# A change to a kernel

A Trainium2 kernel in raw Bass for eight cores. Each change is traced through the code before it is run; then its result is given, and at the end why.

## The inputs

From the reference program:

~~~python
D_MODEL = 1024
BATCH = 4
SEQ = 8192
DEPTH = 1
DEC_BATCH = 16
DEC_SEQ = 64
PAST_LEN = 1024
CHUNK = 64
POOL_WINDOWS = (2, 4, 8, 16)
N_POOL_GROUPS = len(POOL_WINDOWS)
POOL_WIDTH = D_MODEL // 2
POOL_GROUP_DIM = POOL_WIDTH // N_POOL_GROUPS
POOL_HIST = max(POOL_WINDOWS) - 1
GMLP_CHUNK = 128
N_GMLP_HEADS = 4
GMLP_WIDTH = D_MODEL - POOL_WIDTH
GMLP_HEAD_DIM = GMLP_WIDTH // N_GMLP_HEADS
MIX_WIDTH = POOL_WIDTH + GMLP_WIDTH
IN_WIDTH = POOL_WIDTH + 2 * GMLP_WIDTH
D_FF = 4 * D_MODEL
EPS = 1e-6
kernel_name = "hymba_pool_gmlp_stream_step"
def setup_inputs(seed: int = 0) -> dict:
    key = jax.random.key(seed)
    ks = jax.random.split(key, 16)
    f32 = jnp.float32
    nrm = lambda k, s, sc: jax.random.normal(k, s, f32) * sc
    return {
        "x_prompt": nrm(ks[0], (BATCH, SEQ, D_MODEL), 1.0),
        "x_sample": nrm(ks[1], (DEC_BATCH, DEC_SEQ, D_MODEL), 1.0),
        "state_pool": nrm(ks[2], (DEPTH, DEC_BATCH, POOL_HIST, POOL_WIDTH), 1.0),
        "norm1_g": 1.0 + nrm(ks[3], (DEPTH, D_MODEL), 0.02),
        "w_in": nrm(ks[4], (DEPTH, D_MODEL, IN_WIDTH), D_MODEL ** -0.5),
        "pool_w": nrm(ks[5], (DEPTH, N_POOL_GROUPS, POOL_GROUP_DIM, POOL_GROUP_DIM), POOL_GROUP_DIM ** -0.5),
        "pool_scale": 1.0 + nrm(ks[6], (DEPTH, POOL_WIDTH), 0.1),
        "gmlp_ws": nrm(ks[7], (DEPTH, N_GMLP_HEADS, GMLP_CHUNK, GMLP_CHUNK), GMLP_CHUNK ** -0.5),
        "gmlp_b": 1.0 + nrm(ks[8], (DEPTH, N_GMLP_HEADS, GMLP_CHUNK), 0.1),
        "w_out": nrm(ks[9], (DEPTH, MIX_WIDTH, D_MODEL), MIX_WIDTH ** -0.5),
        "norm2_g": 1.0 + nrm(ks[10], (DEPTH, D_MODEL), 0.02),
        "w_up": nrm(ks[11], (DEPTH, D_MODEL, D_FF), D_MODEL ** -0.5),
        "w_down": nrm(ks[12], (DEPTH, D_FF, D_MODEL), D_FF ** -0.5),
        "normf_g": 1.0 + nrm(ks[13], (D_MODEL,), 0.02),
    }
~~~

## The kernel

This version passes the check below. Parts that the changes do not touch are left out, as marked.

~~~python
import contextlib
import numpy as np
import concourse.bass as bass
import concourse.mybir as mybir
from concourse.bass_utils import run_bass_kernel_spmd
F32 = mybir.dt.float32
BF16 = mybir.dt.bfloat16
AF = mybir.ActivationFunctionType
ALU = mybir.AluOpType
NCORES = 8
D = 1024
NT = 3
NS = 11
TOK = NT * 128
NTILES = NT * NS
AW = 432
NRING = 5
NXB = 3
EPS = 1e-6
POOL_W = (2, 4, 8, 16)
ENGS = ("pe", "act", "dve", "pool", "sp")
class Chan:
    def __init__(self, name, inc):
        self.name, self.inc, self.count, self.sem = name, inc, 0, None
class Ev:
    __slots__ = ("chan", "val")
    def __init__(self, chan, val):
        self.chan, self.val = chan, val
class Prog:
    def __init__(self):
        self.ops = {e: [] for e in ENGS}
        self.chans = {}
        self.lastw = {}
        self.readers = {}
        self.engchan = {e: self.chan("c_" + e, 1) for e in ENGS}
    def chan(self, name, inc=16):
        if name not in self.chans:
            self.chans[name] = Chan(name, inc)
        return self.chans[name]
    def add(self, eng, fn, reads=(), writes=(), dma=None, after=()):
        waits = [self.lastw[k] for k in after]
        for r in reads:
            w = self.lastw.get(r)
            if w is not None:
                waits.append(w)
        for wr in writes:
            w = self.lastw.get(wr)
            if w is not None:
                waits.append(w)
            waits.extend(self.readers.get(wr, ()))
        ch = self.engchan[eng] if dma is None else self.chan(dma, 16)
        ch.count += ch.inc
        ev = Ev(ch, ch.count)
        for r in reads:
            self.readers.setdefault(r, []).append(ev)
        for wr in writes:
            self.lastw[wr] = ev
            self.readers[wr] = []
        self.ops[eng].append((fn, waits, ch))
        return ev
    def emit(self, nc, es, final_waits=()):
        for ch in self.chans.values():
            ch.sem = es.enter_context(nc.semaphore(ch.name))
        block = es.enter_context(nc.Block())
        prog = self
        def run(engname, e, final=False):
            waited = {}
            pe_ch = prog.engchan["pe"]
# ... lines 69 to 86 left out
        def _(e):
            run("pe", e)
        @block.scalar
        def _(e):
            run("act", e)
        @block.vector
        def _(e):
            run("dve", e)
        @block.gpsimd
        def _(e):
            run("pool", e)
        @block.sync
        def _(e):
            run("sp", e, final=True)
def build_nc():
    nc = bass.Bass("TRN2", target_bir_lowering=False)
    def din(name, shape, dt=F32):
        return nc.dram_tensor(name, list(shape), dt, kind="ExternalInput").ap()
    def dout(name, shape, dt=F32):
        return nc.dram_tensor(name, list(shape), dt, kind="ExternalOutput").ap()
    xall = din("xall", [NTILES * 128, D])
    xh = din("xh", [16, D])
    rows = din("rows", [1, 2 * D + 512])
    hist = din("hist", [128, 4, 2, 15])
    w_au = din("w_au", [128, 8, 8, 128])
    w_v = din("w_v", [128, 8, 512])
    w_out = din("w_out", [2, 128, 8, 512])
    w_mlp = din("w_mlp", [16, 128, 8, 512])
    pool_w = din("pool_w", [128, 4, 128])
    pool_scale = din("pool_scale", [128, 4])
    gmlp_ws = din("gmlp_ws", [128, 4, 128])
    invc = din("invc", [128, 64])
    gf = din("normf_g", [D])
    yall = dout("yall", [NTILES * 128, D])
    spp = dout("spp", [128, 4, 15])
    sps = dout("sps", [128, 2, 4, 15])
    vs = dout("vs", [128, 512])
    scr = nc.dram_tensor("scr", [16, 128, 8, 512], BF16, kind="Internal").ap()
    P = Prog()
    with contextlib.ExitStack() as es:
        def sb(name, shape, dt):
            return es.enter_context(nc.sbuf_tensor(name, list(shape), dt))
        X = [sb(f"X{b}", [128, NT, D], F32) for b in range(NXB)]
        HB = [sb(f"HB{j}", [128, D], BF16) for j in range(3)]
        HT = sb("HT", [128, 8, 16 + TOK], BF16)
        H2T = sb("H2T", [128, 8, TOK], BF16)
        A = sb("A", [128, 4, AW], F32)
        PQ = [sb(f"PQ{j}", [128, AW], F32) for j in range(2)]
        T16 = sb("T16", [128, 16], F32)
        DT = sb("DT", [128, 4, TOK], BF16)
        UT = sb("UT", [128, 4, TOK], BF16)
        V = sb("V", [128, NT, 512], BF16)
        MIXT = sb("MIXT", [128, 4, TOK], BF16)
        PWF = sb("PWF", [128, 4, 128], F32)
        ST = sb("ST", [128, 32, TOK], BF16)
        VF = X[2][:, 0, 512:1024]
        H2T1 = ST[:, 16:24, :]
        ROWS = ST[0:1, 12:18, :].rearrange("p a t -> p (a t)").bitcast(F32)
        XH = X[2][0:16, 0, :]
        V1 = ST[:, 4:8, :].rearrange("p a t -> p (a t)").rearrange("p (n c) -> p n c", c=512)
        WAU = sb("WAU", [128, 8, 8, 128], BF16)
        WV = sb("WV", [128, 8, 512], BF16)
        WOUT = sb("WOUT", [128, 2, 8, 512], BF16)
        RINGS = sb("RING", [128, NRING, 8, 512], BF16)
        RING = [RINGS[:, s] for s in range(NRING)]
        RFLAT = RINGS[:].rearrange("p s k c -> p (s k c)").bitcast(F32)
# ... lines 153 to 155 left out
        GFB = sb("GFB", [128, D], F32)
        JUNK = sb("JUNK", [128, D], BF16)
        ONE1 = sb("ONE1", [1, 128], F32)
        IDB = sb("IDB", [128, 128], BF16)
        POOLW = sb("POOLW", [128, 4, 128], BF16)
        PSC = sb("PSC", [128, 4], F32)
        INVC = sb("INVC", [128, 64], F32)
        WSMT = sb("WSMT", [128, 4, 128], BF16)
        WSMTS = sb("WSMTS", [128, 4, 128], BF16)
        BB = sb("BB", [128, 4, 128], F32)
        GT = [sb(f"GT{j}", [128, TOK], F32) for j in range(1)]
        HSA = sb("HSA", [128, 4, 2, 15], F32)
        assert (NS - 1) % NXB != 2 and (NS - 2) % NXB != 2
        SS = {k: sb("SS" + k, [128, 4], F32) for k in ("1", "2", "f")}
        RS = {k: sb("RS" + k, [128, 4], F32) for k in ("1", "2", "f")}
        SSE = sb("SSE", [128, 4], F32)
        NEGH = sb("NEGH", [128, 4], F32)
        RT = sb("RT", [128, 4], F32)
        ps = es.enter_context(nc.psum_tensor("ps", [128, 8, 512], F32))
# ... lines 175 to 177 left out
        B0.HT, B0.ho, B0.HTk = HT, 16, [("HT", n) for n in range(NT)]
        B0.A, B0.DT, B0.UT, B0.V, B0.MIXT = A, DT, UT, V, MIXT
# ... lines 180 to 182 left out
        B1.HT, B1.ho, B1.HTk = H2T, 0, [("H2T", n) for n in range(NT)]
        B1.A, B1.DT, B1.UT, B1.V, B1.MIXT = A1, ST[:, 8:12, :], ST[:, 0:4, :], V1, ST[:, 28:32, :]
# ... lines 185 to 187 left out
        def bufs(i):
            return B1 if i == 1 else B0
        def bank(i):
            return ps[:, i, :]
        def bankbf(i):
            return ps[:, i, :].bitcast(BF16)
        front_banks = [0, 1, 2, 3, 4, 5, 6, 7]
        up_banks = [3, 4, 0, 1, 2]
        st = {"wide": True, "front": 0, "up": 0, "hb": 0, "ring": 0, "gt": 0}
        def next_front():
            b = front_banks[st["front"] % len(front_banks)] if st["wide"] else 5 + st["front"] % 3
            st["front"] += 1
            return b
        def next_up():
            b = up_banks[st["up"] % len(up_banks)]
            st["up"] += 1
            return b
        def next_hb():
            j = st["hb"] % 3
            st["hb"] += 1
            return j
        add = P.add
# ... lines 210 to 216 left out
        add("pool", lambda e: e.affine_select(out=IDB[:], in_=IDB[:], compare_op=ALU.not_equal, fill=1.0, base=0,
                                              pattern=[[-1, 128]], channel_multiplier=1),
            writes=["IDB"])
        ROWk = [("ST", j) for j in range(12, 18)]
        add("act", lambda e: e.dma_start(out=ROWS[:, 0:D], in_=rows[:, 0:D]), writes=ROWk, dma="su1")
        add("act", lambda e: e.dma_start(out=XH, in_=xh[:, :]), writes=[("X", 2, 0)], dma="su2")
        add("act", lambda e: e.activation(out=JUNK[:, 0:4], in_=WSMTS[:, 0, 0:4], func=AF.Gelu_apprx_tanh),
            reads=["WSMTS"], writes=["JUNK"])
        def load_x(b, gate=(), n0=0, n1=NT):
            for n in range(n0, n1):
                t = b * NT + n
                add("sp", lambda e, n=n, t=t: e.dma_start(out=X[b][:, n, :], in_=xall[t * 128:(t + 1) * 128, :]),
                    after=gate, writes=[("X", b, n)], dma=f"xld{b}sp_{n}")
        def gen_L(i, q="pool"):
            b = i % NXB
            for n in range(NT):
                t = i * NT + n
                add(q, lambda e, b=b, n=n, t=t: e.dma_start(out=X[b][:, n, :], in_=xall[t * 128:(t + 1) * 128, :]),
                    writes=[("X", b, n)], dma=f"xld{b}_{n}{q}")
        load_x(0)
        for n in range(NT):
            load_x(1, [("X", 0, n)], n, n + 1)
        add("sp", lambda e: e.dma_start(out=INVC[:], in_=invc[:, :]), writes=["INVC"], dma="su6")
        add("sp", lambda e: e.dma_start(out=PSC[:], in_=pool_scale[:, :]), writes=["PSC"], dma="su5")
        def load_mid():
            gate = [("WAU", 4)]
            add("sp", lambda e: e.dma_start(out=PWF[:], in_=pool_w[:, :, :]), after=gate, writes=["PWF"], dma="su7")
            add("sp", lambda e: e.dma_start(out=BB[:].rearrange("p g c -> p (g c)"),
                                            in_=rows[0, 2 * D:2 * D + 512].partition_broadcast(128)),
                after=gate, writes=[("BB", 0)], dma="su3")
            add("sp", lambda e: e.dma_start(out=G2B[:], in_=rows[0, D:2 * D].partition_broadcast(128)),
                after=gate, writes=G2k, dma="su10")
        def gen_foldw():
            for g in range(4):
                add("dve", lambda e, g=g: e.tensor_scalar(out=POOLW[:, g, :], in0=PWF[:, g, :], scalar1=PSC[:, g:g + 1],
                                                          scalar2=None, op0=ALU.mult),
                    reads=["PWF", "PSC"], writes=["POOLW"])
        def load_wau(m0, m1, gate=()):
            add("pool", lambda e: e.dma_start(out=WAU[:, m0:m1], in_=w_au[:, m0:m1]),
                after=gate, writes=[("WAU", m) for m in range(m0, m1)], dma=f"wau{m0}")
        def load_rest():
            for j in range(2):
                add("pool", lambda e, j=j: e.dma_start(out=WV[:, 4 * j:4 * j + 4], in_=w_v[:, 4 * j:4 * j + 4]),
                    writes=[("WV", j)], dma=f"wv{j}")
                if j == 0:
                    add("pool", lambda e: e.dma_start(out=WSMT[0:64], in_=gmlp_ws[0:64]), writes=[("WSMT", 0)], dma="su8a")
                    add("pool", lambda e: e.dma_start(out=WSMT[64:128, :, 64:128], in_=gmlp_ws[64:128, :, 64:128]),
                        writes=[("WSMT", 1)], dma="su8b")
            for j in range(2):
                add("pool", lambda e, j=j: e.dma_start(out=WOUT[:, j], in_=w_out[j]),
                    writes=[("WOUT", j)] + [("WOUTp", j, g) for g in range(4)], dma=f"wout{j}")
        def gen_setup_late():
            for h in range(2):
                add("pool", lambda e, h=h: e.dma_start(out=WSMTS[h * 64:(h + 1) * 64, :, h * 64:(h + 1) * 64],
                                                       in_=gmlp_ws[0:64, :, 0:64]),
                    reads=["WSMTS"], writes=[("WSMTSd", h)], dma=f"su9_{h}")
            add("sp", lambda e: e.dma_start(out=GFB[:], in_=gf.partition_broadcast(128)), writes=["GFB"], dma="su4")
            add("sp", lambda e: e.dma_start(out=HSA[:], in_=hist[:, :, :, :]), writes=["HSA"], dma="hs")
        def norm_square(kind, j, ap, res, np_=128):
            add("act", lambda e, ap=ap, j=j: e.activation(out=JUNK[0:np_, 0:ap.shape[-1]], in_=ap, func=AF.Square,
                                                         scale=1.0 / 32, accum_out=SS[kind][0:np_, j:j + 1]),
                reads=list(res), writes=[("SSc", kind, j), "JUNK"])
        def norm_rs(kind, j0, j1, np_=128):
            js = range(j0, j1)
            R = RS[kind][0:np_, j0:j1]
            add("pool", lambda e: e.tensor_scalar(out=R, in0=SS[kind][0:np_, j0:j1], scalar1=EPS, scalar2=None, op0=ALU.add),
                reads=[("SSc", kind, j) for j in js], writes=[("RS", kind, j) for j in js])
            norm_pow(kind, j0, j1, np_)
        def norm_pow(kind, j0, j1, np_=128):
            R = RS[kind][0:np_, j0:j1]
            add("pool", lambda e: e.tensor_tensor(out=R, in0=R, in1=NEGH[0:np_, j0:j1], op=ALU.pow),
                reads=["NEGH"], writes=[("RS", kind, j) for j in range(j0, j1)])
        def norm_stats(kind, srcs, squares_done=False):
            if not squares_done:
                for j, (ap, res) in enumerate(srcs):
                    norm_square(kind, j, ap, res)
            norm_rs(kind, 0, len(srcs))
        def norm_apply(kind, j, ap, res, gb, gbres):
            hb = next_hb()
            add("dve", lambda e: e.scalar_tensor_tensor(out=HB[hb][:], in0=ap, scalar=RS[kind][:, j:j + 1], in1=gb[:],
                                                        op0=ALU.mult, op1=ALU.mult),
                reads=list(res) + [("RS", kind, j)] + gbres, writes=[("HB", hb)])
            return hb
        def norm_T(hb, dstT, dst_res, ncol0, np_=128):
            fb = next_front()
            src, res = (HB[hb], [("HB", hb)]) if isinstance(hb, int) else hb
            def tr(e):
                for k in range(8):
                    i_ = e.transpose(out=bankbf(fb)[:, k * 128:k * 128 + np_], in_=src[0:np_, k * 128:(k + 1) * 128],
                                     identity=IDB[0:np_, 0:np_])
                return i_
            add("pe", tr, reads=res + ["IDB"], writes=[("BANK", fb)])
            add("act", lambda e: e.activation(out=dstT[:, :, ncol0:ncol0 + np_],
                                              in_=bankbf(fb)[:, 0:1024].rearrange("p (k t) -> p k t", t=128)[:, :, 0:np_],
                                              func=AF.Copy),
                writes=[("BANK", fb)] + (dst_res if isinstance(dst_res, list) else [dst_res]))
        def norm_T_dma(hb, dstT, dst_res, ncol0, ch):
            add("sp", lambda e: e.dma_start_transpose(out=dstT[:, :, ncol0:ncol0 + 128], in_=HB[hb][:]),
                reads=[("HB", hb)], writes=[dst_res], dma=ch)
        def segs(i):
            if i == NS - 1:
                return [(16, 0, 256), (288, 256, 64), (368, 320, 64)]
            return [(16, 0, TOK)]
        hbs = {}
        G1k, G2k = ([(k, 0), (k, 512)] for k in ("G1B", "G2B"))
        fin = []
        fin_y = {}
        W0 = 16 + TOK
        HBH = DT[:].rearrange("p g t -> p (g t)")[0:16, 0:D]
        DTall = [("DT", g) for g in range(4)]
        def gen_warm(cnt):
            fb = 7
            rhs = WSMTS[:].rearrange("p g c -> p (g c)")
            def mm(e):
                for _ in range(cnt):
                    i_ = e.matmul(bank(fb)[:, :], lhsT=WSMTS[:, 0, :], rhs=rhs, start=True, stop=True)
                return i_
            add("pe", mm, reads=["WSMTS"], writes=[("BANK", fb)])
        def gen_rows(c0, c1):
            dst = [(G1B, "G1B", 0), (G1B, "G1B", 512)]
            ev = []
            for c in range(c0, c1):
                fb = next_front()
                t, k, o = dst[c]
                add("pe", lambda e, fb=fb, c=c: e.matmul(bank(fb)[:, :], lhsT=ONE1[:], rhs=ROWS[:, c * 512:(c + 1) * 512],
                                                        start=True, stop=True),
                    reads=["ONE1"] + ROWk, writes=[("BANK", fb)])
                ev.append(lambda fb=fb, t=t, k=k, o=o: add("dve", lambda e: e.tensor_copy(out=t[:, o:o + 512], in_=bank(fb)[:, :]),
                                                           writes=[("BANK", fb), (k, o)]))
            return ev
        def first_sq(s, n):
            norm_square("12"[s], n, X[s][:, n, :], [("X", s, n)])
        def first_apply(s, n):
            hbs.setdefault(("1", s), []).append(norm_apply("12"[s], n, X[s][:, n, :], [("X", s, n)], G1B, G1k))
        def gen_N1_elem(i):
            b = i % NXB
            srcs = [(X[b][:, n, :], [("X", b, n)]) for n in range(NT)]
            norm_stats("1", srcs)
            hbs[("1", i)] = [norm_apply("1", n, X[b][:, n, :], [("X", b, n)], G1B, G1k) for n in range(NT)]
        def gen_N1_T(i, n0=0, n1=NT):
            for n in range(n0, n1):
                if i > 3:
                    norm_T_dma(hbs[("1", i)][n], HT, ("HT", n), 16 + n * 128, f"tr1_{n}")
                else:
                    B = bufs(i)
                    norm_T(hbs[("1", i)][n], B.HT, B.HTk[n], B.ho + n * 128)
        def gen_WI_au(i, m0=0, m1=8):
            sg = segs(i)
            B = bufs(i)
            ho = B.ho
            for m in range(m0, m1):
                fb = next_front()
                h0 = 0 if (i == 0 and m < 4) else 16
                def mm(e, m=m, fb=fb, h0=h0):
                    for k in range(8):
                        i_ = e.matmul(bank(fb)[:, h0:16 + TOK], lhsT=WAU[:, m, k, :], rhs=B.HT[:, k, ho - 16 + h0:ho + TOK],
                                      start=(k == 0), stop=(k == 7))
                    return i_
                add("pe", mm, reads=B.HTk + ([("HT", NT)] if h0 == 0 else []) + [("WAU", m)], writes=[("BANK", fb)])
                if h0 == 0:
                    add("act", lambda e, m=m, fb=fb: e.activation(out=A[:, m, 0:W0], in_=bank(fb)[:, 0:W0], func=AF.Copy),
                        writes=[("BANK", fb), ("A", m), ("Ah", m)])
                elif m < 4:
                    for (acol, tok0, ln) in sg:
                        add("act", lambda e, m=m, fb=fb, acol=acol, tok0=tok0, ln=ln: e.activation(
                            out=B.A[:, m, acol:acol + ln], in_=bank(fb)[:, 16 + tok0:16 + tok0 + ln], func=AF.Copy),
                            writes=[("BANK", fb), B.Ak(m)])
                else:
                    add("act", lambda e, m=m, fb=fb: e.activation(out=B.UT[:, m - 4, :], in_=bank(fb)[:, 16:16 + TOK],
                                                                  func=AF.Gelu_apprx_tanh),
                        writes=[("BANK", fb), B.UTk(m - 4)])
        def gen_WI_v(i, n0=0, n1=NT):
            B = bufs(i)
            for n in range(n0, n1):
                fb = next_front()
                is_sample = (i * NT + n == NTILES - 1)
                def mm(e, n=n, fb=fb):
                    for k in range(8):
                        i_ = e.matmul(bank(fb)[:, :], lhsT=B.HT[:, k, B.ho + n * 128:B.ho + (n + 1) * 128], rhs=WV[:, k, :],
                                      start=(k == 0), stop=(k == 7))
                    return i_
                add("pe", mm, reads=[B.HTk[n], ("WV", 0), ("WV", 1)], writes=[("BANK", fb)])
                if not is_sample:
                    add("act", lambda e, n=n, fb=fb: e.activation(out=B.V[:, n, :], in_=bank(fb)[:, :],
                                                                  func=AF.Gelu_apprx_tanh),
                        writes=[("BANK", fb)] + B.Vk(n))
                else:
                    add("act", lambda e, n=n, fb=fb: e.activation(out=VF, in_=bank(fb)[:, :],
                                                                  func=AF.Gelu_apprx_tanh),
                        writes=[("BANK", fb), ("X", 2, 0)])
                    add("dve", lambda e, n=n: e.tensor_copy(out=V[:, n, :], in_=VF), reads=[("X", 2, 0)], writes=[("V", n)])
                    fin.append(add("pool", lambda e: e.dma_start(out=vs[:, :], in_=VF), reads=[("X", 2, 0)], dma="o_vs"))
        def gen_PL(i):
            sg = segs(i)
            B = bufs(i)
            W = AW if i == NS - 1 else 16 + TOK
            if i == NS - 1:
                for s in range(2):
                    c0 = 272 + 80 * s
                    add("dve", lambda e, s=s, c0=c0: e.tensor_copy(out=A[:, :, c0 + 1:c0 + 16], in_=HSA[:, :, s, :]),
                        reads=["HSA"], writes=[("A", g) for g in range(4)])
                Aall = [("A", g) for g in range(4)]
                fin.append(add("sp", lambda e: e.dma_start(out=spp[:, :, :], in_=A[:, :, 257:272]), reads=Aall, dma="o_spp"))
                for s in range(2):
                    c0 = 337 + 80 * s
                    fin.append(add("sp", lambda e, s=s, c0=c0: e.dma_start(out=sps[:, s], in_=A[:, :, c0:c0 + 15]),
                                   reads=Aall, dma=f"o_sps{s}"))
            for g in range(4):
                src = B.A[:, g, :]
                src_res = [B.Ak(g), B.Ahk(g)]
                cur = None
                sh = 1
                for lvl in range(g + 1):
                    dstj = lvl % 2
                    dst = PQ[dstj]
                    lo = 2 * sh - 1
                    if lvl == 0:
                        i0, i1 = src[:, lo:W], src[:, lo - sh:W - sh]
                        rd = src_res
                    else:
                        i0, i1 = cur[:, lo:W], cur[:, lo - sh:W - sh]
                        rd = [("PQ", 1 - dstj)]
                    add("dve", lambda e, dst=dst, lo=lo, i0=i0, i1=i1: e.tensor_tensor(out=dst[:, lo:W], in0=i0, in1=i1,
                                                                                    op=ALU.add),
                        reads=rd, writes=[("PQ", dstj)])
                    cur = dst
                    curj = dstj
                    sh *= 2
                wg = POOL_W[g]
                for (acol, tok0, ln) in sg:
                    add("dve", lambda e, g=g, cur=cur, acol=acol, tok0=tok0, ln=ln, wg=wg: e.scalar_tensor_tensor(
                        out=B.DT[:, g, tok0:tok0 + ln], in0=cur[:, acol:acol + ln], scalar=1.0 / wg,
                        in1=B.A[:, g, acol:acol + ln], op0=ALU.mult, op1=ALU.subtract),
                        reads=[("PQ", curj), B.Ak(g)], writes=[B.DTk(g)])
                if i == 0:
                    add("dve", lambda e, g=g, cur=cur: e.tensor_tensor(out=T16[:], in0=cur[:, 16:32],
                                                                       in1=INVC[:, g * 16:(g + 1) * 16], op=ALU.mult),
                        reads=[("PQ", curj), "INVC"], writes=["T16"])
                    add("dve", lambda e, g=g: e.tensor_tensor(out=DT[:, g, 0:16], in0=T16[:], in1=A[:, g, 16:32],
                                                              op=ALU.subtract),
                        reads=["T16", ("A", g)], writes=[("DT", g)])
            if i < NS - 1:
                N = bufs(i + 1)
                add("dve", lambda e: e.tensor_copy(out=N.A[:, :, 0:16], in_=B.A[:, :, TOK:TOK + 16]),
                    reads=[B.Ak(g) for g in range(4)], writes=[N.Ahk(g) for g in range(4)])
        def gen_PG_pieces(i):
            pieces = []
            B = bufs(i)
            def gmlp_piece(g):
                fb = next_front()
                def mm(e, g=g, fb=fb):
                    for n in range(NT):
                        smp = (i * NT + n == NTILES - 1)
                        wm = WSMTS if smp else WSMT
                        i_ = e.matmul(bank(fb)[:, n * 128:(n + 1) * 128], lhsT=B.V[:, n, g * 128:(g + 1) * 128], rhs=wm[:, g, :],
                                      start=True, stop=True)
                    return i_
# ... lines 474 to 508 left out
        def gen_WO_pe(i, squares=False, n0=0, n1=NT, kind="2"):
            b = i % NXB
            B = bufs(i)
            MIXall = [B.DTk(k) for k in range(4)] + [B.MIXk(k) for k in range(4)]
            for n in range(n0, n1):
                for hh in range(2):
                    fb = next_front()
                    def mm(e, n=n, hh=hh, fb=fb):
                        for k in range(8):
                            src = B.DT[:, k] if k < 4 else B.MIXT[:, k - 4]
                            i_ = e.matmul(bank(fb)[:, :], lhsT=src[:, n * 128:(n + 1) * 128],
                                          rhs=WOUT[:, hh, k, :], start=(k == 0), stop=(k == 7))
                        return i_
# ... lines 522 to 528 left out
        def gen_N2_apply(i, n, kind="2"):
            b = i % NXB
            hbs.setdefault(("2", i), []).append(norm_apply(kind, n, X[b][:, n, :], [("X", b, n)], G2B, G2k))
        def gen_N2_elem(i, squares_done=False):
            b = i % NXB
            norm_stats("2", [(X[b][:, n, :], [("X", b, n)]) for n in range(NT)], squares_done=squares_done)
            for n in range(NT):
                gen_N2_apply(i, n)
        def gen_N2_T(i, n0=0, n1=NT):
            for n in range(n0, n1):
                hb = hbs[("2", i)][n]
                if i > 1:
                    norm_T_dma(hb, H2T, ("H2T", n), n * 128, f"tr2_{n}")
                elif i == 1:
                    norm_T(hb, H2T1, [("ST", 16 + k) for k in range(8)], n * 128)
                else:
                    norm_T(hb, H2T, ("H2T", n), n * 128)
        pending_stores = []
        def flush_stores():
            while pending_stores:
                s_, q_ = pending_stores.pop(0)
                add("sp", lambda e, s_=s_, q_=q_: e.dma_start(out=scr[q_], in_=RING[s_]),
                    reads=[("RING", s_)], writes=[("SCR", q_)], dma=f"scrst{s_}")
# ... lines 552 to 554 left out
        def ring_slot(i, q):
            return ring_at[(i, q)] % NRING
        def ring_load(at):
            if at >= len(ring_seq):
                return
            i, q = ring_seq[at]
            s = at % NRING
            if i == 0:
                held = []
                if at == 4:
                    held = [("A1", g) for g in range(4)] + [("A1h", g) for g in range(4)]
                add("pool", lambda e, s=s, q=q: e.dma_start(out=RING[s], in_=w_mlp[q]),
                    writes=[("RING", s)] + held, dma=f"ringc{s}")
                flush_stores()
                pending_stores.append((s, q))
            else:
                flush_stores()
                add("sp", lambda e, s=s, q=q: e.dma_start(out=RING[s], in_=scr[q]),
                    reads=[("SCR", q)], writes=[("RING", s)], dma=f"ring{s}")
        def ring_next(i, q):
            ring_load(ring_at[(i, q)] + NRING)
        def gen_pair_UP(b, m0, m1, halves=(0, 1)):
            for m in range(m0, m1):
                q = 2 * b + m // 4
                s = ring_slot(0, q)
                for h in halves:
                    ub = next_up()
                    HX = (H2T, H2T1)[h]
                    rd = [("H2T", n) for n in range(NT)] if h == 0 else [("ST", 16 + k) for k in range(8)]
                    def mm(e, m=m, s=s, ub=ub, HX=HX):
                        for k in range(8):
                            i_ = e.matmul(bank(ub)[:, 0:TOK], lhsT=RING[s][:, k, (m % 4) * 128:(m % 4 + 1) * 128],
                                          rhs=HX[:, k, :], start=(k == 0), stop=(k == 7))
                        return i_
# ... lines 589 to 596 left out
        def gen_pair_DN(b, hh, h):
            q = 8 + 4 * hh + b
            s = ring_slot(0, q)
            for n in range(NT):
                ub = next_up()
                def mm(e, n=n, s=s, ub=ub):
                    for kk in range(8):
                        i_ = e.matmul(bank(ub)[:, :], lhsT=ST[:, h * 8 + kk, n * 128:(n + 1) * 128], rhs=RING[s][:, kk, :],
                                      start=(kk == 0), stop=(kk == 7))
                    return i_
                add("pe", mm, reads=[("ST", h * 8 + kk) for kk in range(8)] + [("RING", s)], writes=[("BANK", ub)])
                add("dve", lambda e, n=n, ub=ub: e.tensor_tensor(
                    out=X[h][:, n, hh * 512:(hh + 1) * 512], in0=bank(ub)[:, :], in1=X[h][:, n, hh * 512:(hh + 1) * 512],
                    op=ALU.add),
                    writes=[("BANK", ub), ("X", h, n)])
        def gen_UP(i, m0, m1):
            H2all = [("H2T", n) for n in range(NT)]
            for m in range(m0, m1):
                q = m // 4
                s = ring_slot(i, q)
                ub = (m + 3) % 5
                def mm(e, m=m, s=s, ub=ub):
                    for k in range(8):
                        i_ = e.matmul(bank(ub)[:, 0:TOK], lhsT=RING[s][:, k, (m % 4) * 128:(m % 4 + 1) * 128],
                                      rhs=H2T[:, k, :], start=(k == 0), stop=(k == 7))
                    return i_
# ... lines 623 to 629 left out
        def gen_tail(i, n, hh, c0, c1, ub, col, last_part):
            b = i % NXB
            t = i * NT + n
            XG = X[(i + 2) % NXB]
# ... lines 634 to 639 left out
            S = SS["f2"[hh]][:, col:col + 1]
# ... lines 641 to 652 left out
        def gen_tail_out(i, n):
            t = i * NT + n
            XG = X[(i + 2) % NXB]
# ... lines 656 to 664 left out
            for hi, q in enumerate(("act", "sp")):
                fin_y[("end", n, hi)] = add(q, lambda e, hi=hi: e.dma_start(
                    out=yall[t * 128:(t + 1) * 128, hi * 512:hi * 512 + 512], in_=XG[:, n, hi * 512:hi * 512 + 512]),
                    reads=[("XG", n, hi)], dma=f"yend_{n}_{hi}")
        def gen_DN(i, hh, kg, tile_final=False):
            b = i % NXB
            q = 8 + hh * 4 + kg
            s = ring_slot(i, q)
            for n in range(NT):
                def mm(e, n=n):
                    for kk in range(8):
                        i_ = e.matmul(bank(n)[:, :], lhsT=ST[:, kg * 8 + kk, n * 128:(n + 1) * 128], rhs=RING[s][:, kk, :],
                                      start=(kg == 0 and kk == 0), stop=(kg == 3 and kk == 7))
                    return i_
# ... lines 679 to 687 left out
        def gen_DN_last(i):
            slots = [ring_slot(i, 12 + kg) for kg in range(4)]
            for n in range(NT):
                parts = [(0, 512)] if n < NT - 1 else [(0, 256), (256, 512)]
                for j, (p0, p1) in enumerate(parts):
                    ub = n + 2 * j
                    for kg in range(4):
                        def mm(e, n=n, p0=p0, p1=p1, ub=ub, kg=kg):
                            for kk in range(8):
                                i_ = e.matmul(bank(ub)[:, 0:p1 - p0], lhsT=ST[:, kg * 8 + kk, n * 128:(n + 1) * 128],
                                              rhs=RING[slots[kg]][:, kk, p0:p1],
                                              start=(kg == 0 and kk == 0), stop=(kg == 3 and kk == 7))
                            return i_
# ... lines 701 to 703 left out
                gen_tail_out(i, n)
        def gen_final(i, tiles=None, squares_done=False, store=True):
            b = i % NXB
            tiles = list(range(NT)) if tiles is None else tiles
            srcs = [(X[b][:, n, :], [("X", b, n)]) for n in tiles]
# ... lines 709 to 715 left out
            if store:
                gen_ystore(i, tiles)
        def gen_ystore(i, tiles, q="pool"):
            b = i % NXB
            for n in tiles:
                t = i * NT + n
                fin_y[(q, b, n)] = add(q, lambda e, n=n, t=t: e.dma_start(out=yall[t * 128:(t + 1) * 128, :], in_=X[b][:, n, :]),
                                    reads=[("X", b, n)], dma=f"yst{b}_{n}{q}")
        def emit_rows(c0, c1):
            for ev in gen_rows(c0, c1):
                ev()
        gen_warm(5)
        emit_rows(0, 2)
        gen_warm(5)
        first_sq(0, 0)
        norm_rs("1", 0, 1)
        first_sq(0, 1)
        first_apply(0, 0)
        load_wau(0, 1, [("X", 0, 1)])
        norm_rs("1", 1, 2)
        first_sq(0, 2)
        first_apply(0, 1)
        load_wau(1, 2)
        norm_square("1", NT, XH, [("X", 2, 0)], 16)
        gen_N1_T(0, 0, 1)
        norm_rs("1", 2, 3)
        norm_rs("1", NT, NT + 1, 16)
        load_wau(2, 4, [("X", 0, 2)])
        first_apply(0, 2)
        gen_warm(3)
        gen_N1_T(0, 1, 2)
        add("dve", lambda e: e.scalar_tensor_tensor(out=HBH, in0=XH, scalar=RS["1"][0:16, NT:NT + 1], in1=G1B[0:16],
                                                    op0=ALU.mult, op1=ALU.mult),
            reads=[("X", 2, 0), ("RS", "1", NT)] + G1k, writes=DTall)
        gen_warm(5)
        gen_N1_T(0, 2, 3)
        gen_warm(4)
        norm_T((HBH, DTall), HT, ("HT", NT), 0, 16)
        gen_warm(3)
        first_sq(1, 0)
        norm_rs("2", 0, 1)
        first_sq(1, 1)
        first_apply(1, 0)
        load_wau(4, 6, [("X", 1, 1)])
        norm_rs("2", 1, 2)
        gen_WI_au(0, 0, 1)
        first_sq(1, 2)
        first_apply(1, 1)
        norm_rs("2", 2, 3)
        load_wau(6, 8)
        load_rest()
        gen_WI_au(0, 1, 3)
        first_apply(1, 2)
        load_mid()
        gen_N1_T(1, 0, 2)
        gen_WI_au(0, 3, 4)
        gen_N1_T(1, 2, 3)
        gen_PL(0)
        gen_WI_au(0, 4, 5)
        gen_WI_au(1, 0, 4)
        gen_PL(1)
        gen_foldw()
        gen_WI_au(0, 5, 6)
        gen_WI_au(1, 4, 6)
        for m in (6,):
            gen_WI_au(0, m, m + 2)
            gen_WI_au(1, m, m + 2)
        for at in range(2):
            ring_load(at)
        gen_L(2)
        for at in range(2, 5):
            ring_load(at)
        gen_setup_late()
# ... lines 789 to 803 left out
        gen_WO_pe(1, n1=1)
# ... lines 805 to 809 left out
        gen_WO_pe(1, n0=1, n1=2)
# ... lines 811 to 814 left out
        gen_WO_pe(1, n0=2)
# ... lines 816 to 939 left out
_NC_CACHE = {}
def kernel(x_prompt, x_sample, state_pool, norm1_g, w_in, pool_w, pool_scale, gmlp_ws, gmlp_b,
# ... lines 942 to 944 left out
    x_sample = np.asarray(x_sample, f32)
    state_pool = np.asarray(state_pool, f32)
    B, S, _ = x_prompt.shape
    half = S // 2
    if "nc" not in _NC_CACHE:
        _NC_CACHE["nc"] = build_nc()
    nc = _NC_CACHE["nc"]
    wi = np.asarray(w_in, f32)[0].reshape(8, 128, 1536)
    wu = np.asarray(w_up, f32)[0].reshape(8, 128, 8, 512)
    wd = np.asarray(w_down, f32)[0].reshape(4, 8, 128, 2, 512)
    shared = {
        "w_au": np.ascontiguousarray(wi[:, :, 0:1024].reshape(8, 128, 8, 128).transpose(1, 2, 0, 3)),
        "w_v": np.ascontiguousarray(wi[:, :, 1024:1536].transpose(1, 0, 2)),
        "w_out": np.ascontiguousarray(np.asarray(w_out, f32)[0].reshape(8, 128, 2, 512).transpose(2, 1, 0, 3)),
        "w_mlp": np.concatenate([wu.transpose(2, 1, 0, 3), wd.transpose(3, 0, 2, 1, 4).reshape(8, 128, 8, 512)], axis=0),
        "pool_w": np.ascontiguousarray(np.asarray(pool_w, f32)[0].transpose(2, 0, 1)),
        "pool_scale": np.ascontiguousarray(np.asarray(pool_scale, f32)[0].reshape(4, 128).T),
        "gmlp_ws": np.ascontiguousarray(np.asarray(gmlp_ws, f32)[0].transpose(2, 0, 1)),
        "rows": np.concatenate([np.asarray(norm1_g, f32)[0], np.asarray(norm2_g, f32)[0],
                                np.asarray(gmlp_b, f32)[0].reshape(512)])[None],
        "normf_g": np.ascontiguousarray(np.asarray(normf_g, f32)),
    }
    invc = np.zeros((2, 128, 64), f32)
    for g, w in enumerate(POOL_W):
        for t in range(16):
# ... lines 970 to 986 left out
    res = run_bass_kernel_spmd(nc, in_maps, core_ids=list(range(NCORES)))
# ... lines 988 to 1004 left out
~~~

## The check

Each version is built for the chip and then run in the instruction-level simulator with its race detector on. The run must end, and the outputs must be finite and agree with the reference within bounds. A version can fail by a data race, a semaphore race, a deadlock, NaN or inf, wrong values, a read of memory that it has not written, or a refusal by the build. The simulator fills memory that was never written with NaN and refuses most reads of bytes that still belong to an earlier tile. The race detector takes semaphore waits and drains, with what follows from them, as order. Queue order serves between TensorE's matmuls and transposes, except in the row-tile case below; on another engine it does not order a compute instruction's write after an earlier compute instruction's read, whatever the distance. It also counts as data races, when nothing orders them, two engines on one PSUM bank and 32-partition quadrant, reads included; two matmuls from different row tiles of one tiling mode into one bank and quadrant; and two Pool instructions in which different Q7 cores both read or both write the same 16 partitions, the cores being counted from each operand's start partition. A wait on an engine's compute instruction covers its earlier compute instructions. Most reads of SBUF or PSUM bytes last written under another tensor's name are refused, padding included.

## Change 1, to the kernel above

~~~diff
--- before.py
+++ after.py
@@ -108,8 +108,8 @@
     xh = din("xh", [16, D])
     rows = din("rows", [1, 2 * D + 512])
     hist = din("hist", [128, 4, 2, 15])
-    w_au = din("w_au", [128, 8, 8, 128])
-    w_v = din("w_v", [128, 8, 512])
+    w_au = din("w_au", [8, 128, 8, 128])
+    w_v = din("w_v", [2, 128, 4, 512])
     w_out = din("w_out", [2, 128, 8, 512])
     w_mlp = din("w_mlp", [16, 128, 8, 512])
     pool_w = din("pool_w", [128, 4, 128])
@@ -227,19 +227,17 @@
                 t = b * NT + n
                 add("sp", lambda e, n=n, t=t: e.dma_start(out=X[b][:, n, :], in_=xall[t * 128:(t + 1) * 128, :]),
                     after=gate, writes=[("X", b, n)], dma=f"xld{b}sp_{n}")
-        def gen_L(i, q="pool"):
+        def gen_L(i, q="pool", n0=0, n1=NT):
             b = i % NXB
-            for n in range(NT):
+            for n in range(n0, n1):
                 t = i * NT + n
                 add(q, lambda e, b=b, n=n, t=t: e.dma_start(out=X[b][:, n, :], in_=xall[t * 128:(t + 1) * 128, :]),
                     writes=[("X", b, n)], dma=f"xld{b}_{n}{q}")
         load_x(0)
-        for n in range(NT):
-            load_x(1, [("X", 0, n)], n, n + 1)
         add("sp", lambda e: e.dma_start(out=INVC[:], in_=invc[:, :]), writes=["INVC"], dma="su6")
         add("sp", lambda e: e.dma_start(out=PSC[:], in_=pool_scale[:, :]), writes=["PSC"], dma="su5")
         def load_mid():
-            gate = [("WAU", 4)]
+            gate = [("WV", 0)]
             add("sp", lambda e: e.dma_start(out=PWF[:], in_=pool_w[:, :, :]), after=gate, writes=["PWF"], dma="su7")
             add("sp", lambda e: e.dma_start(out=BB[:].rearrange("p g c -> p (g c)"),
                                             in_=rows[0, 2 * D:2 * D + 512].partition_broadcast(128)),
@@ -251,12 +249,11 @@
                 add("dve", lambda e, g=g: e.tensor_scalar(out=POOLW[:, g, :], in0=PWF[:, g, :], scalar1=PSC[:, g:g + 1],
                                                           scalar2=None, op0=ALU.mult),
                     reads=["PWF", "PSC"], writes=["POOLW"])
-        def load_wau(m0, m1, gate=()):
-            add("pool", lambda e: e.dma_start(out=WAU[:, m0:m1], in_=w_au[:, m0:m1]),
-                after=gate, writes=[("WAU", m) for m in range(m0, m1)], dma=f"wau{m0}")
+        def load_wau(m, gate=()):
+            add("pool", lambda e: e.dma_start(out=WAU[:, m], in_=w_au[m]), after=gate, writes=[("WAU", m)], dma=f"wau{m}")
         def load_rest():
             for j in range(2):
-                add("pool", lambda e, j=j: e.dma_start(out=WV[:, 4 * j:4 * j + 4], in_=w_v[:, 4 * j:4 * j + 4]),
+                add("pool", lambda e, j=j: e.dma_start(out=WV[:, 4 * j:4 * j + 4], in_=w_v[j]),
                     writes=[("WV", j)], dma=f"wv{j}")
                 if j == 0:
                     add("pool", lambda e: e.dma_start(out=WSMT[0:64], in_=gmlp_ws[0:64]), writes=[("WSMT", 0)], dma="su8a")
@@ -297,7 +294,7 @@
                                                         op0=ALU.mult, op1=ALU.mult),
                 reads=list(res) + [("RS", kind, j)] + gbres, writes=[("HB", hb)])
             return hb
-        def norm_T(hb, dstT, dst_res, ncol0, np_=128):
+        def norm_T(hb, dstT, dst_res, ncol0, np_=128, shared=None):
             fb = next_front()
             src, res = (HB[hb], [("HB", hb)]) if isinstance(hb, int) else hb
             def tr(e):
@@ -306,6 +303,15 @@
                                      identity=IDB[0:np_, 0:np_])
                 return i_
             add("pe", tr, reads=res + ["IDB"], writes=[("BANK", fb)])
+            if shared is not None:
+                add("dve", lambda e: e.tensor_copy(out=dstT[:, 4:8, ncol0:ncol0 + np_],
+                                                   in_=bankbf(fb)[:, 512:1024].rearrange("p (k t) -> p k t", t=128)[:, :, 0:np_]),
+                    reads=[("BANK", fb)], writes=[shared])
+                add("act", lambda e: e.activation(out=dstT[:, 0:4, ncol0:ncol0 + np_],
+                                                  in_=bankbf(fb)[:, 0:512].rearrange("p (k t) -> p k t", t=128)[:, :, 0:np_],
+                                                  func=AF.Copy),
+                    reads=[("BANK", fb)], writes=[dst_res])
+                return
             add("act", lambda e: e.activation(out=dstT[:, :, ncol0:ncol0 + np_],
                                               in_=bankbf(fb)[:, 0:1024].rearrange("p (k t) -> p k t", t=128)[:, :, 0:np_],
                                               func=AF.Copy),
@@ -353,38 +359,46 @@
             srcs = [(X[b][:, n, :], [("X", b, n)]) for n in range(NT)]
             norm_stats("1", srcs)
             hbs[("1", i)] = [norm_apply("1", n, X[b][:, n, :], [("X", b, n)], G1B, G1k) for n in range(NT)]
-        def gen_N1_T(i, n0=0, n1=NT):
+        def gen_N1_T(i, n0=0, n1=NT, shared=False):
             for n in range(n0, n1):
                 if i > 3:
                     norm_T_dma(hbs[("1", i)][n], HT, ("HT", n), 16 + n * 128, f"tr1_{n}")
                 else:
                     B = bufs(i)
-                    norm_T(hbs[("1", i)][n], B.HT, B.HTk[n], B.ho + n * 128)
-        def gen_WI_au(i, m0=0, m1=8):
-            sg = segs(i)
+                    norm_T(hbs[("1", i)][n], B.HT, B.HTk[n], B.ho + n * 128, shared=("HTd", i, n) if shared else None)
+        def gen_WI_au(i, m0=0, m1=8, n0=0, n1=NT):
             B = bufs(i)
-            ho = B.ho
+            c0, c1 = n0 * 128, n1 * 128
+            sg = segs(i) if n1 - n0 == NT else [(16 + c0, c0, c1 - c0)]
             for m in range(m0, m1):
                 fb = next_front()
-                h0 = 0 if (i == 0 and m < 4) else 16
-                def mm(e, m=m, fb=fb, h0=h0):
+                def mm(e, m=m, fb=fb):
                     for k in range(8):
-                        i_ = e.matmul(bank(fb)[:, h0:16 + TOK], lhsT=WAU[:, m, k, :], rhs=B.HT[:, k, ho - 16 + h0:ho + TOK],
+                        i_ = e.matmul(bank(fb)[:, c0:c1], lhsT=WAU[:, m, k, :], rhs=B.HT[:, k, B.ho + c0:B.ho + c1],
                                       start=(k == 0), stop=(k == 7))
                     return i_
-                add("pe", mm, reads=B.HTk + ([("HT", NT)] if h0 == 0 else []) + [("WAU", m)], writes=[("BANK", fb)])
-                if h0 == 0:
-                    add("act", lambda e, m=m, fb=fb: e.activation(out=A[:, m, 0:W0], in_=bank(fb)[:, 0:W0], func=AF.Copy),
-                        writes=[("BANK", fb), ("A", m), ("Ah", m)])
-                elif m < 4:
+                add("pe", mm, reads=B.HTk[n0:n1] + [("HTd", i, n) for n in range(n0, n1)] + [("WAU", m)], writes=[("BANK", fb)])
+                if m < 4:
                     for (acol, tok0, ln) in sg:
                         add("act", lambda e, m=m, fb=fb, acol=acol, tok0=tok0, ln=ln: e.activation(
-                            out=B.A[:, m, acol:acol + ln], in_=bank(fb)[:, 16 + tok0:16 + tok0 + ln], func=AF.Copy),
+                            out=B.A[:, m, acol:acol + ln], in_=bank(fb)[:, tok0:tok0 + ln], func=AF.Copy),
                             writes=[("BANK", fb), B.Ak(m)])
                 else:
-                    add("act", lambda e, m=m, fb=fb: e.activation(out=B.UT[:, m - 4, :], in_=bank(fb)[:, 16:16 + TOK],
+                    add("act", lambda e, m=m, fb=fb: e.activation(out=B.UT[:, m - 4, c0:c1], in_=bank(fb)[:, c0:c1],
                                                                   func=AF.Gelu_apprx_tanh),
                         writes=[("BANK", fb), B.UTk(m - 4)])
+        def gen_WI_halo():
+            fb = next_front()
+            def mm(e):
+                for m in range(4):
+                    for k in range(8):
+                        i_ = e.matmul(bank(fb)[:, m * 16:m * 16 + 16], lhsT=WAU[:, m, k, :], rhs=HT[:, k, 0:16],
+                                      start=(k == 0), stop=(k == 7))
+                return i_
+            add("pe", mm, reads=[("HT", NT)] + [("WAU", m) for m in range(4)], writes=[("BANK", fb)])
+            add("act", lambda e: e.activation(out=A[:, :, 0:16], in_=bank(fb)[:, 0:64].rearrange("p (g t) -> p g t", t=16),
+                                              func=AF.Copy),
+                writes=[("BANK", fb)] + [("Ah", g) for g in range(4)])
         def gen_WI_v(i, n0=0, n1=NT):
             B = bufs(i)
             for n in range(n0, n1):
@@ -395,7 +409,7 @@
                         i_ = e.matmul(bank(fb)[:, :], lhsT=B.HT[:, k, B.ho + n * 128:B.ho + (n + 1) * 128], rhs=WV[:, k, :],
                                       start=(k == 0), stop=(k == 7))
                     return i_
-                add("pe", mm, reads=[B.HTk[n], ("WV", 0), ("WV", 1)], writes=[("BANK", fb)])
+                add("pe", mm, reads=[B.HTk[n], ("HTd", i, n), ("WV", 0), ("WV", 1)], writes=[("BANK", fb)])
                 if not is_sample:
                     add("act", lambda e, n=n, fb=fb: e.activation(out=B.V[:, n, :], in_=bank(fb)[:, :],
                                                                   func=AF.Gelu_apprx_tanh),
@@ -406,7 +420,7 @@
                         writes=[("BANK", fb), ("X", 2, 0)])
                     add("dve", lambda e, n=n: e.tensor_copy(out=V[:, n, :], in_=VF), reads=[("X", 2, 0)], writes=[("V", n)])
                     fin.append(add("pool", lambda e: e.dma_start(out=vs[:, :], in_=VF), reads=[("X", 2, 0)], dma="o_vs"))
-        def gen_PL(i):
+        def gen_PL(i, g0=0, g1=4):
             sg = segs(i)
             B = bufs(i)
             W = AW if i == NS - 1 else 16 + TOK
@@ -421,7 +435,7 @@
                     c0 = 337 + 80 * s
                     fin.append(add("sp", lambda e, s=s, c0=c0: e.dma_start(out=sps[:, s], in_=A[:, :, c0:c0 + 15]),
                                    reads=Aall, dma=f"o_sps{s}"))
-            for g in range(4):
+            for g in range(g0, g1):
                 src = B.A[:, g, :]
                 src_res = [B.Ak(g), B.Ahk(g)]
                 cur = None
@@ -455,7 +469,7 @@
                     add("dve", lambda e, g=g: e.tensor_tensor(out=DT[:, g, 0:16], in0=T16[:], in1=A[:, g, 16:32],
                                                               op=ALU.subtract),
                         reads=["T16", ("A", g)], writes=[("DT", g)])
-            if i < NS - 1:
+            if i < NS - 1 and g1 == 4:
                 N = bufs(i + 1)
                 add("dve", lambda e: e.tensor_copy(out=N.A[:, :, 0:16], in_=B.A[:, :, TOK:TOK + 16]),
                     reads=[B.Ak(g) for g in range(4)], writes=[N.Ahk(g) for g in range(4)])
@@ -724,62 +738,74 @@
         def emit_rows(c0, c1):
             for ev in gen_rows(c0, c1):
                 ev()
+        def first_rs(s, n):
+            norm_rs("12"[s], n, n + 1)
         gen_warm(5)
         emit_rows(0, 2)
         gen_warm(5)
+        load_wau(0, [("X", 0, 0)])
         first_sq(0, 0)
-        norm_rs("1", 0, 1)
+        first_rs(0, 0)
+        first_apply(0, 0)
+        load_wau(1)
         first_sq(0, 1)
-        first_apply(0, 0)
-        load_wau(0, 1, [("X", 0, 1)])
-        norm_rs("1", 1, 2)
+        first_rs(0, 1)
+        first_apply(0, 1)
+        gen_L(1, "pool", 0, 1)
+        load_wau(2)
         first_sq(0, 2)
-        first_apply(0, 1)
-        load_wau(1, 2)
+        first_rs(0, 2)
+        first_apply(0, 2)
+        load_wau(3)
+        gen_L(1, "pool", 1, 2)
+        load_wau(4)
+        gen_N1_T(0, 0, 1)
+        gen_warm(4)
+        gen_N1_T(0, 1, 2)
+        gen_warm(4)
+        gen_N1_T(0, 2, 3, shared=True)
+        gen_warm(3)
+        first_sq(1, 0)
+        first_rs(1, 0)
+        first_apply(1, 0)
+        load_wau(5)
+        gen_L(1, "pool", 2, 3)
+        load_wau(6)
+        load_wau(7)
+        gen_WI_au(0, 0, 1)
         norm_square("1", NT, XH, [("X", 2, 0)], 16)
-        gen_N1_T(0, 0, 1)
-        norm_rs("1", 2, 3)
         norm_rs("1", NT, NT + 1, 16)
-        load_wau(2, 4, [("X", 0, 2)])
-        first_apply(0, 2)
-        gen_warm(3)
-        gen_N1_T(0, 1, 2)
         add("dve", lambda e: e.scalar_tensor_tensor(out=HBH, in0=XH, scalar=RS["1"][0:16, NT:NT + 1], in1=G1B[0:16],
                                                     op0=ALU.mult, op1=ALU.mult),
             reads=[("X", 2, 0), ("RS", "1", NT)] + G1k, writes=DTall)
-        gen_warm(5)
-        gen_N1_T(0, 2, 3)
-        gen_warm(4)
+        gen_WI_au(0, 1, 3)
+        gen_N1_T(1, 0, 1, shared=True)
+        gen_WI_au(0, 3, 4)
+        first_sq(1, 1)
+        first_rs(1, 1)
+        first_apply(1, 1)
+        load_rest()
+        load_mid()
+        gen_WI_au(1, 0, 4, 0, 1)
         norm_T((HBH, DTall), HT, ("HT", NT), 0, 16)
-        gen_warm(3)
-        first_sq(1, 0)
-        norm_rs("2", 0, 1)
-        first_sq(1, 1)
-        first_apply(1, 0)
-        load_wau(4, 6, [("X", 1, 1)])
-        norm_rs("2", 1, 2)
-        gen_WI_au(0, 0, 1)
+        gen_WI_au(0, 4, 5)
+        gen_WI_halo()
+        gen_WI_au(0, 5, 6)
+        gen_WI_au(1, 4, 6, 0, 1)
+        gen_PL(0, 0, 3)
+        gen_N1_T(1, 1, 2)
         first_sq(1, 2)
-        first_apply(1, 1)
-        norm_rs("2", 2, 3)
-        load_wau(6, 8)
-        load_rest()
-        gen_WI_au(0, 1, 3)
+        first_rs(1, 2)
         first_apply(1, 2)
-        load_mid()
-        gen_N1_T(1, 0, 2)
-        gen_WI_au(0, 3, 4)
+        gen_WI_au(0, 6, 7)
+        gen_WI_au(1, 0, 6, 1, 2)
+        gen_WI_au(0, 7, 8)
         gen_N1_T(1, 2, 3)
-        gen_PL(0)
-        gen_WI_au(0, 4, 5)
-        gen_WI_au(1, 0, 4)
+        gen_WI_au(1, 6, 8, 0, 2)
+        gen_PL(0, 3, 4)
+        gen_WI_au(1, 0, 8, 2, 3)
         gen_PL(1)
         gen_foldw()
-        gen_WI_au(0, 5, 6)
-        gen_WI_au(1, 4, 6)
-        for m in (6,):
-            gen_WI_au(0, m, m + 2)
-            gen_WI_au(1, m, m + 2)
         for at in range(2):
             ring_load(at)
         gen_L(2)
@@ -953,8 +979,8 @@
     wu = np.asarray(w_up, f32)[0].reshape(8, 128, 8, 512)
     wd = np.asarray(w_down, f32)[0].reshape(4, 8, 128, 2, 512)
     shared = {
-        "w_au": np.ascontiguousarray(wi[:, :, 0:1024].reshape(8, 128, 8, 128).transpose(1, 2, 0, 3)),
-        "w_v": np.ascontiguousarray(wi[:, :, 1024:1536].transpose(1, 0, 2)),
+        "w_au": np.ascontiguousarray(wi[:, :, 0:1024].reshape(8, 128, 8, 128).transpose(2, 1, 0, 3)),
+        "w_v": np.ascontiguousarray(wi[:, :, 1024:1536].reshape(2, 4, 128, 512).transpose(0, 2, 1, 3)),
         "w_out": np.ascontiguousarray(np.asarray(w_out, f32)[0].reshape(8, 128, 2, 512).transpose(2, 1, 0, 3)),
         "w_mlp": np.concatenate([wu.transpose(2, 1, 0, 3), wd.transpose(3, 0, 2, 1, 4).reshape(8, 128, 8, 512)], axis=0),
         "pool_w": np.ascontiguousarray(np.asarray(pool_w, f32)[0].transpose(2, 0, 1)),
~~~

### Trace

1. The hunks, in order.
- `w_au` becomes [8,128,8,128], `w_v` [2,128,4,512]: DRAM shapes.
- `gen_L` gains `n0, n1`; the SP `load_x(1, ...)` loop goes; `load_mid` gates on `("WV", 0)`.
- `load_wau(m)`: one DMA per m, semaphore `wau{m}`, eight channels instead of five.
- `load_rest` reads `w_v[j]`.
- `norm_T` gains `shared`: a DVE copy of `bankbf(fb)[:, 512:1024]` and an ACT copy of `bankbf(fb)[:, 0:512]`, new key `("HTd", i, n)`.
- `gen_N1_T` passes `shared`; `gen_WI_au` gains a tile range, PSUM columns `c0:c1`.
- New `gen_WI_halo`: one bank, columns 0:64, into `A[:, :, 0:16]`.
- `gen_WI_v` reads `("HTd", i, n)`.
- `gen_PL` gains `g0, g1`; the halo copy needs `g1 == 4`.
- The prologue is reordered; `shared=True` for tiles (0,2) and (1,0).
- Host transposes for `w_au`, `w_v`.

2. Layouts. `wi[:, :, 0:1024].reshape(8, 128, 8, 128)` has axes (k, p, m, c); `transpose(2, 1, 0, 3)` gives (m, p, k, c). So `w_au[m]` is [p, k, c], which is `WAU[:, m]`. For `w_v`, `reshape(2, 4, 128, 512)` is (j, kk, p, c) with k = 4j+kk, and `transpose(0, 2, 1, 3)` makes `w_v[j]` [p, kk, c], matching `WV[:, 4 * j:4 * j + 4]`. Both DMAs cast fp32 to bf16 from the Pool queue, the queue that the Trainium skill, "DMA: Bandwidth & Descriptors", requires for a cast.

3. `after=` keys. `add` runs `self.lastw[k] for k in after`, so a key needs an earlier writer. `load_wau(0, [("X", 0, 0)])` follows `load_x(0)`. `load_mid()` follows `load_rest()`, which writes `("WV", 0)`. The keys `("HTd", i, n)` appear under `reads`, which use `lastw.get(r)`, so an unwritten one adds no wait. No build error arises here.

4. Banks. The body of `run` and the key helpers `Ak`, `Ahk`, `UTk` are left out. With `st["wide"]` True, `next_front()` counts from 0: `emit_rows(0, 2)` takes banks 0 and 1, `gen_N1_T(0, 0, 1)` bank 2, `gen_N1_T(0, 1, 2)` bank 3, `gen_N1_T(0, 2, 3, shared=True)` bank 4. Then `gen_WI_au(0, 0, 1)` takes 5, `gen_WI_au(0, 1, 3)` 6 and 7, and `gen_N1_T(1, 0, 1, shared=True)` bank 0.

5. The shared path on bank 4. Is anything ordering the two evacuations?
- `add("pe", tr, ..., writes=[("BANK", fb)])` sets `lastw[("BANK", 4)]` to the PE event and empties its readers.
- The DVE copy has `reads=[("BANK", fb)], writes=[shared]`. It waits on the PE event; `("HTd", 0, 2)` has no writer and no reader. It joins the readers.
- The ACT copy has `reads=[("BANK", fb)], writes=[dst_res]`. The loop `for r in reads` appends only `lastw`, the same PE event. Readers are appended only in `for wr in writes`, and `("HT", 2)` has none.

Neither copy waits on the other directly. The unshared path puts the bank under `writes`, which serialises its users; this path does not.

6. Is there an indirect order? For DVE before ACT, some ACT wait up to this copy must follow the DVE copy. All such waits name events added earlier: the transposes of bank 4 waited on `("HB", 2)`, written by `first_apply(0, 2)`, which precedes the copy on DVE. For ACT before DVE, the ACT copy is added later, so no wait of the DVE copy or its predecessors can follow from it. Both are released by one PE semaphore value.

7. Footprint. `bankbf(4)` is 1024 bf16, 2048 bytes, one bank. ACT reads bytes 0..1023, DVE bytes 1024..2047, both on partitions 0..127, all four quadrants. The Trainium skill, "PSUM — Partial Sum Buffer", states that ScalarE and VectorE reading one bank and quadrant collide even on disjoint columns, and the check counts two engines on one bank and quadrant, reads included, as a data race. The pair qualifies. It recurs on bank 0 for tile (1,0). The operands themselves are legal: DVE has one PSUM input, bf16, and an SBUF output; the SBUF halves `HT[:, 4:8, 272:400]` and `HT[:, 0:4, 272:400]` are disjoint.

8. Does anything fail earlier? Before bank 4 come the row matmuls, `first_sq/first_rs/first_apply` for tiles 0..2, and Pool DMAs. `gen_warm` writes `("BANK", 7)` on PE alone. Each `first_sq` writes `"JUNK"` and waits on the previous writer. HB slots go 0, 1, 2, and the transposes read them under `("HB", hb)`. `gen_L(1, "pool", 0, 1)` is the first writer of `X[1][:, 0]`; the removed loop carried only the gate on `("X", 0, n)`, other bytes. Its semaphore `xld1_0pool` is reused at i = 4 with count 32, after waiting on `("X", 1, 0)`, so one DMA is in flight at a time. `load_wau(5)` to `(7)` and `first_sq(1, 0)` come after. The printed lines show no earlier fault.

9. HB reuse afterwards. `first_apply(1, 0)` takes HB 0 and waits on its reader, the transpose of tile (0,0). `first_apply(1, 1)` takes HB 1, `first_apply(1, 2)` HB 2; each is added before its `gen_N1_T(1, n, n + 1)`, so `hbs[("1", 1)][n]` exists.

10. `gen_WI_au`. Full range: `c0, c1` = 0, 384, fp32 columns inside one bank; token t now sits at column t, and the copies read `tok0:tok0 + ln`, for i = 10 0:256, 256:320, 320:384. For `gen_WI_au(1, 0, 6, 1, 2)`: columns 128:256, `sg` = [(144, 128, 128)]. Coverage for i = 1: tile 0 gets m 0..3, 4..5, 6..7; tile 1 gets 0..5, 6..7; tile 2 gets 0..7. `gen_WI_au(1, 6, 8, 0, 2)` has `n1 - n0` = 2 and m ≥ 4, writing `B.UT[:, m - 4, 0:256]`. The `("HTd", i, n)` read orders the matmul after the DVE half.

11. `gen_WI_halo`. Four groups in one bank, columns 0:16 to 48:64, run one after another in PE order. Each `start` clears bits only after the previous group has ended, and data stays. The rhs `HT[:, k, 0:16]` is written by `norm_T((HBH, DTall), HT, ("HT", NT), 0, 16)` just before. `A[:, :, 0:16]` is written under `("Ah", g)` ahead of `gen_PL(0, 0, 3)`, whose DT writes wait on the transpose that read HBH through `DTall`.

12. `gen_PL` split. `gen_PL(0, 3, 4)` restarts PQ at `lvl == 0` and does the halo copy into `A1` before `gen_PL(1)`. One later hazard: writers of `("H2T", 0)` wait on matmul readers of that key, which themselves followed `("HTd", 1, 0)`, so the DVE half is covered.

13. Weighing. Shapes, keys and coverage hold. The unordered ACT and DVE reads of bank 4 rest on the printed lines of `add` and exist on every schedule, early in the prologue, with a repeat on bank 0. The forecast is a data race, a PSUM bank conflict in the first `shared=True` call of `norm_T`.

Verdict before the run: it fails with a data race (chance of passing: 3 in 100).

### Result

The version failed with a data race.

~~~text
PsumBankConflict: PSUM bank conflict (core 0): DVE READ(ps) and the earlier Activation READ(ps) both use PSUM bank 4, partitions 0-31, and nothing orders them: the earlier instruction is Activation instruction #9 and engine DVE is only synchronized with Activation instructions through #6.
Prior Instruction I-7793 : ACT Activation out=[dt.bfloat16@HT_set+272:[[3200, 128], [400, 4], [1, 128]]] in=[dt.bfloat16@ps_set+4096:[[8192, 128], [1, 512]], 0, 1, 0] func=ActivationFunctionType.Copy  update:S[c_act]++1
Current Instruction I-9241 : DVE TensorCopy out=[dt.bfloat16@HT_set+1872:[[3200, 128], [400, 4], [1, 128]]] in=[dt.bfloat16@ps_set+4608:[[8192, 128], [1, 512]]]  update:S[c_dve]++1
~~~

## Trying a fix

Steps 5 to 7 found it: bank 4, `DVE READ(ps)` at column 4608 against Activation #9 at 4096, for tile (0,2). With `("BANK", fb)` under `reads`, neither copy waits for the other. Moving the key to `writes` in both also covers bank 0.

~~~diff
--- before.py
+++ after.py
@@ -307,9 +307,9 @@
                 add("dve", lambda e: e.tensor_copy(out=dstT[:, 4:8, ncol0:ncol0 + np_],
                                                    in_=bankbf(fb)[:, 512:1024].rearrange("p (k t) -> p k t", t=128)[:, :, 0:np_]),
-                    reads=[("BANK", fb)], writes=[shared])
+                    writes=[("BANK", fb), shared])
                 add("act", lambda e: e.activation(out=dstT[:, 0:4, ncol0:ncol0 + np_],
                                                   in_=bankbf(fb)[:, 0:512].rearrange("p (k t) -> p k t", t=128)[:, :, 0:np_],
                                                   func=AF.Copy),
-                    reads=[("BANK", fb)], writes=[dst_res])
+                    writes=[("BANK", fb), dst_res])
                 return
             add("act", lambda e: e.activation(out=dstT[:, :, ncol0:ncol0 + np_],
~~~

The DVE copy waits for the transpose as last writer of the bank, and the ACT copy then waits for the DVE copy. The next PE user waits for ACT and so for both. Every wait names an earlier `add`, so no cycle arises, and no semaphore or byte is added. What remains is a second fault in the reordered prologue or its left-out aliases; the printed keys show none. Chance of passing: 88 in 100.

The patched version passed the check.

The pass confirms that the order between the two copies closes the race; the patched version was not run on a chip. The patch cures the fault and keeps the split between the engines, but gives up the overlap: the ACT copy now always waits for the DVE copy. Both changed lines ran together. By the printed `add`, either alone would already order the two copies, but neither was run alone. Bank 0 for tile (1,0) is mended by the same lines, and the printed code shows no other place to mend.

## Why change 1 failed

The rule that decides the case is the check's: two engines on one PSUM bank and 32-partition quadrant, reads included, need an order. The Trainium skill, "PSUM — Partial Sum Buffer", agrees: colliding reads raise `PSUM_COLLISION` and mostly return wrong data, so results on a chip could be wrong too. Before the change, ACT alone evacuated the bank, with `("BANK", fb)` under `writes`.

The trace in hindsight. Step 5 decided it, and steps 6 and 7, which ruled out an indirect order and gave the footprint, hold as well.

Step 8 relied on the left-out `run`, on setup lines that are not printed and, for the reuse of `xld1_0pool` at i = 4, on a later `gen_L` call that is not printed either; the message, naming bank 4 first, shows that the check reported nothing before it. Steps 11 and 12 used the left-out `Ak`, `Ahk` and `DTk` helpers. Step 11 says that the halo's transpose comes just before `gen_WI_halo()`; `gen_WI_au(0, 4, 5)` stands between them, which changes nothing, since the key `("HT", NT)` orders the pair. The failing run did not reach the repeat on bank 0 for tile (1,0); the patched version, whose same lines order that pair too, ran through it and passed, so no fault of another kind showed behind the first.

To carry over. When a change splits one PSUM evacuation between ScalarE and VectorE, check whether both read the same bank and quadrant and whether the dependency tracker orders reader against reader. Disjoint columns of one bank do not make the pair safe.
